# A change to a kernel

A Trainium2 kernel in raw Bass. Each change is traced through the code before it is run; then its result is given, and at the end why.

## The inputs

From the reference program:

~~~python
D_MODEL = 1024
BATCH = 1
SEQ = 256
DEPTH = 2
N_MIXERS = 3
Q_BLOCK = 128
ROPE_THETA = 500000.0
EPS = 1e-6
MAX_POS_OFFSET = 4096
SB_HEADS = 8
SB_HEAD_DIM = D_MODEL // SB_HEADS
MLA_HEADS = 8
MLA_Q_LORA = 256
MLA_KV_LORA = 128
MLA_NOPE_DIM = 128
MLA_ROPE_DIM = 64
MLA_V_DIM = D_MODEL // MLA_HEADS
DSA_HEADS = 8
DSA_KV_HEADS = 2
DSA_HEAD_DIM = 128
DSA_ROT_DIM = DSA_HEAD_DIM // 4
IDX_HEADS = 8
IDX_DIM = 64
IDX_ROT_DIM = IDX_DIM // 4
DSA_TOPK_MAX = 256
DSA_IN_WIDTH = (DSA_HEADS * DSA_HEAD_DIM + 2 * DSA_KV_HEADS * DSA_HEAD_DIM
                + IDX_HEADS * IDX_DIM + IDX_DIM + IDX_HEADS)
D_FF = 2816
N_EXPERTS = 8
TOP_K = 2
D_FF_EXPERT = 1408
kernel_name = 'hybrid_sb_mla_dsa_moe_adaln'
_drawn_inputs = setup_inputs
def setup_inputs(seed: int = 0) -> dict:
    key = jax.random.key(seed)
    keys = iter(jax.random.split(key, 40))
    def nrm(shape, scale):
        return jax.random.normal(next(keys), shape, jnp.float32) * scale
    def gain(shape):
        return 1.0 + nrm(shape, 0.02)
    d = D_MODEL
    n_a, n_b, n_c = _n_layers_of(N_MIXERS, 0), _n_layers_of(N_MIXERS, 1), _n_layers_of(N_MIXERS, 2)
    n_dense, n_moe = _n_layers_of(2, 0), _n_layers_of(2, 1)
    x = nrm((BATCH, SEQ, d), 1.0)
    c = nrm((BATCH, d), 1.0)
    offset = jax.random.randint(next(keys), (BATCH, 1), 0, MAX_POS_OFFSET, dtype=jnp.int32)
    positions = offset + jnp.arange(SEQ, dtype=jnp.int32)[None, :]
    return {
        'x': x,
        'c': c,
        'positions': positions,
        'ada_w': nrm((DEPTH, d, 6 * d), 0.5 * d ** -0.5),
        'ada_b': nrm((DEPTH, 6 * d), 0.02),
        'norm_g': gain((DEPTH, 4, d)),
        'sb_w_in': nrm((n_a, d, 3 * SB_HEADS * SB_HEAD_DIM), d ** -0.5),
        'sb_w_out': nrm((n_a, SB_HEADS * SB_HEAD_DIM, d), (SB_HEADS * SB_HEAD_DIM) ** -0.5),
        'mla_w_in': nrm((n_b, d, MLA_Q_LORA + MLA_KV_LORA + MLA_ROPE_DIM), d ** -0.5),
        'mla_g_q': gain((n_b, MLA_Q_LORA)),
        'mla_w_q_up': nrm((n_b, MLA_Q_LORA, MLA_HEADS * (MLA_NOPE_DIM + MLA_ROPE_DIM)), MLA_Q_LORA ** -0.5),
        'mla_g_kv': gain((n_b, MLA_KV_LORA)),
        'mla_w_kv_up': nrm((n_b, MLA_KV_LORA, MLA_HEADS * (MLA_NOPE_DIM + MLA_V_DIM)), MLA_KV_LORA ** -0.5),
        'mla_w_out': nrm((n_b, MLA_HEADS * MLA_V_DIM, d), (MLA_HEADS * MLA_V_DIM) ** -0.5),
        'dsa_w_in': nrm((n_c, d, DSA_IN_WIDTH), d ** -0.5),
        'dsa_g_kidx': gain((n_c, IDX_DIM)),
        'dsa_w_out': nrm((n_c, DSA_HEADS * DSA_HEAD_DIM, d), (DSA_HEADS * DSA_HEAD_DIM) ** -0.5),
        'ffn_w_gu': nrm((n_dense, d, 2 * D_FF), d ** -0.5),
        'ffn_w_down': nrm((n_dense, D_FF, d), D_FF ** -0.5),
        'moe_w_router': nrm((n_moe, d, N_EXPERTS), d ** -0.5),
        'moe_b_router': nrm((n_moe, N_EXPERTS), 0.01),
        'moe_w_gu': nrm((n_moe, N_EXPERTS, d, 2 * D_FF_EXPERT), d ** -0.5),
        'moe_w_down': nrm((n_moe, N_EXPERTS, D_FF_EXPERT, d), D_FF_EXPERT ** -0.5),
    }
def setup_inputs(seed=0):
    import zlib
    import numpy as np
    out = dict(_drawn_inputs(seed))
    spreads = {}
    factors = {'mla_g_q': 5.632, 'mla_g_kv': 3.383, 'moe_b_router': 3.139}
    for name, (base, spread) in spreads.items():
        noise = np.random.default_rng([zlib.crc32(name.encode()), seed]).standard_normal(out[name].shape)
        drawn = base * np.exp(spread * noise) if base else spread * noise
        out[name] = __import__('jax').numpy.asarray(drawn.astype(out[name].dtype))
    for name, factor in factors.items():
        out[name] = (out[name] * factor).astype(out[name].dtype)
    return out
~~~

## The kernel

This version passes the check below. Parts that the changes do not touch are left out, as marked.

~~~python
from contextlib import ExitStack
import concourse.bass as bass
from concourse import mybir
F32 = mybir.dt.float32
F32R = mybir.dt.float32r
I32 = mybir.dt.int32
ALU = mybir.AluOpType
ACT = mybir.ActivationFunctionType
AX = mybir.AxisListType
P = 128
T = 256
TC = T // P
D = 1024
DC = D // P
# ... lines 15 to 23 left out
QW = NOPE + ROPE
KVW = 2 * P
# ... lines 26 to 32 stand in the diff
NEG = -1.0e30
MAGIC = 12582912.0
# ... lines 35 to 40 left out
def trunk(nc, x_d, c_d, pos_d, ada_w, ada_b, norm_g, sb_w_in, sb_w_out, mla_w_in, mla_g_q, mla_w_q_up,
# ... lines 42 to 86 left out
        for h in range(2):
            add_weight("mla_out", rows_view(mla_w_out[0], 4 * h, 4, g * 512, 512), (4, 512))
# ... lines 89 to 104 stand in the diff
        n = 1
        for s in shape:
            n *= s
        return n
    ctx = ExitStack()
    with ctx:
        cursor = [(nc.sbuf_base + 63) // 32 * 32]
        def sb(name, shape, dt=F32, at=None):
            if at is None:
                at = cursor[0]
                cursor[0] += (4 * piece_elems(shape[1:]) + 31) // 32 * 32
            return nc.alloc_sbuf_tensor_at(name, shape, dt, offset=at)
# ... lines 117 to 121 left out
        xhat = sb("xhat", [P, TC, D])
        hT_at = cursor[0]
        hT_hi = sb("hT_hi", [P, DC, T], F32R)
        hT_lo = sb("hT_lo", [P, DC, T], F32R)
# ... lines 126 to 138 stand in the diff
        cond = sb("cond", [P, DC])
        shift = sb("shift", [P, 4, DC])
        scale = sb("scale", [P, 4, DC])
# ... lines 142 to 153 left out
        br = sb("br", [E, 1])
        lg = sb("lg", [P, TC, E])
# ... lines 156 to 159 left out
        one1 = sb("one1", [P, TC, E])
        one2 = sb("one2", [P, TC, E])
        lg2 = sb("lg2", [P, TC, E])
        top8b = sb("top8b", [P, TC, 8])
# ... lines 164 to 172 stand in the diff
        acc = sb("acc", [P, 6 * D])
        base = cursor[0]
        t32 = sb("t32", [P, DC, T], at=base + 36864)
        junk = sb("junk", [P, D], at=base)
# ... lines 177 to 194 left out
        qnT = sb("qnT", [P, MLA_H, T], at=hT_at)
        knT = sb("knT", [P, MLA_H, T], at=hT_at + 8192)
        qrT = sb("qrT", [ROPE, MLA_H, T], at=acc_at)
# ... lines 198 to 222 stand in the diff
            return ctx.enter_context(nc.semaphore(name))
        landed = [sem(f"landed{r}") for r in range(R)]
        s_x, s_rows, s_small, s_out = sem("s_x"), sem("s_rows"), sem("s_small"), sem("s_out")
        freed = sem("freed")
        hi_done = sem("hi_done")
        used = sem("used")
        consts, idn = sem("consts"), sem("idn")
# ... lines 230 to 235 left out
        mod_mm, mod_ok = sem("mod_mm"), sem("mod_ok")
# ... lines 237 to 254 left out
        rT_mm, rT_a, rT_d = sem("rT_mm"), sem("rT_a"), sem("rT_d")
        s_mm, smax_ok, exp_ok, prob_ok, pT_mm, pT_ok = (sem("s_mm"), sem("smax_ok"), sem("exp_ok"),
# ... lines 257 to 272 stand in the diff
            total[n % R] += 16 * (2 if len(shape) == 3 else 1)
            filled.append(total[n % R])
        before_visits = [max([filled[n] for n in range(r, N0, R)]) for r in range(R)]
# ... lines 276 to 293 left out
        def chain(eng, step_sem):
            count = [0]
            def link(ins):
                ins.then_inc(step_sem, 1)
                count[0] += 1
                eng.wait_ge(step_sem, count[0])
# ... lines 300 to 302 left out
        def _(sp):
            sp.dma_start(rows[COND_ROW:NROWS, :], c_d).then_inc(s_rows, 16)
            sp.dma_start(rows[0:12, :], ada_b.rearrange("l (s n) -> (l s) n", s=6)).then_inc(s_rows, 16)
            sp.dma_start(rows[12:20, :], norm_g.rearrange("l s n -> (l s) n")).then_inc(s_rows, 16)
            for n, (_, _, src, shape) in enumerate(stream):
# ... lines 308 to 313 stand in the diff
                        sp.wait_ge(freed, N0 + k - R + 1 + NK * i)
                        src, shape = expert_piece(i - lo, k)
                        load(sp, N0 + k, src, shape)
            visit_experts(0, E)
            sp.wait_ge(visit_ok, 1)
            last = sp.value_load(n_end[0:1, 0:1], min_val=E, max_val=2 * E)
            with sp.If(last > E):
                visit_experts(E, 2 * E)
        @block.gpsimd
# ... lines 323 to 335 stand in the diff
                               pattern=[[-1, P]], channel_multiplier=1).then_inc(consts, 1)
            pool.affine_select(out=before[:, :], in_=ones[:, :], compare_op=ALU.is_gt, fill=0.0, base=0,
                               pattern=[[1, P]], channel_multiplier=-1).then_inc(consts, 1)
            pool.affine_select(out=causal[:, :], in_=causal[:, :], compare_op=ALU.is_ge, fill=NEG, base=0,
                               pattern=[[-1, P]], channel_multiplier=1).then_inc(consts, 1)
            for n, g in enumerate((1, 0)):
                for ready, masked in ((sp_ok, sp_masked), (a_ok, a_masked)):
                    pool.wait_ge(ready, n + 1)
                    for b in (0, 2):
# ... lines 345 to 350 stand in the diff
            act.dma_start(x[:, :, :], x_d[0].rearrange("(c p) n -> p c n", p=P)).then_inc(s_x, 16)
# ... lines 352 to 359 left out
            def hi(m):
                n = no_of[m]
                wait_piece(act, n)
                if m >= 2:
                    act.wait_ge(used, m - 1)
                cols_n = piece_elems(stream[n][3])
                act.activation(w_hi[m % 2][:, 0:cols_n], ring[n % R][:, 0:cols_n], ACT.Copy).then_inc(hi_done, 1)
# ... lines 367 to 503 left out
            for u in range(2):
                act.wait_ge(used, M + 3 + u)
                for c in range(TC):
                    for s in range(2):
                        act.activation(qn[:, c, u * 768 + s * 384:u * 768 + (s + 1) * 384],
                                       ps[:, 4 * (1 - u) + 2 * c + s, 0:384], ACT.Copy,
                                       scale=float(QW) ** -0.5).then_inc(ev_q, 1)
            act.wait_ge(used, M + 5)
            for c in (1, 0):
                for s in range(4):
                    act.activation(kvn[:, c, s * 512:(s + 1) * 512], ps[:, 4 * c + s, :], ACT.Copy).then_inc(ev_kv, 1)
# ... lines 515 to 532 left out
            for k in range(2, 4):
                hi(M + k)
            warm(ACT.Sqrt)
            branch_squares(8, 7, 0, M + 3, mjunk)
            modulated_hi(3)
# ... lines 538 to 564 stand in the diff
            with act.Fori(0, last) as i:
                def ehi(k):
                    wait_expert_piece(act, i, k)
                    act.wait_ge(used, M0 + k - NB + 1 + NK * i)
# ... lines 569 to 604 stand in the diff
                act.wait_ge(x_done, 3 * TC + c + 1)
# ... lines 606 to 608 left out
        def _(dve):
            link = chain(dve, dve_step)
            pieces = [0]
            def lo(m):
# ... lines 613 to 617 left out
                dve.tensor_tensor(w_lo[m % 2][:, 0:cols_n], ring[n % R][:, 0:cols_n],
                                  w_hi[m % 2][:, 0:cols_n].bitcast(F32), ALU.subtract).then_inc(freed, 1)
            def ada(count):
                for _ in range(count):
# ... lines 622 to 627 left out
                    if k == 0:
                        dve.tensor_scalar(dst, ring[n % R][:, :], cond[:, 0:1], None, ALU.mult).then_inc(freed, 1)
# ... lines 630 to 672 left out
            def gate_rows(n, w, b0):
# ... lines 674 to 676 left out
                dve.tensor_tensor(g, ps[:, b0:b0 + 2, :], g, ALU.mult).then_inc(gate_ok, 1)
            def residual(q, u, srcs, w):
                for c in range(TC):
# ... lines 680 to 684 left out
                    dve.tensor_tensor(x[:, c, :], x[:, c, :], xhat[:, c, :], ALU.add).then_inc(x_done, 1)
                dve.wait_ge(x_done, TC * (q + 1))
            def head_lo(g, n):
                dve.wait_ge(oT_hi, n + 1)
                dve.tensor_tensor(hT_lo[:, 4 * g:4 * g + 4, :], ps[:, 4 * g:4 * g + 4, 0:T],
                                  hT_hi[:, 4 * g:4 * g + 4, :].bitcast(F32), ALU.subtract).then_inc(oT_lo, 1)
            dve.wait_ge(rowsT, 1)
            dve.tensor_copy(cols[:, :, :], ps[:, 5, 0:DC * NROWS].rearrange("p (k r) -> p k r", k=DC)).then_inc(cols_ok, 1)
# ... lines 693 to 701 left out
            ada(1)
# ... lines 703 to 709 stand in the diff
                for s in range(2):
                    ins = dve.tensor_scalar(ang[:, s, c, :], ps[:, 6, 0:HR], pos_f[:, c:c + 1], None, ALU.mult)
# ... lines 712 to 846 left out
            for g in range(2):
# ... lines 848 to 852 left out
                dve.tensor_tensor(late, late, rsum[:, g, 1, :].unsqueeze(2).broadcast_to([P, 4, 2 * P]),
                                  ALU.mult).then_inc(prob_ok, 1)
            for g in range(2):
                dve.wait_ge(pT_mm, g + 1)
                dve.tensor_copy(prob[g][:, :, :, :].rearrange("p h b n -> p h (b n)"),
# ... lines 858 to 865 stand in the diff
            normalise(8)
            mod_cols(3, 4)
# ... lines 868 to 878 stand in the diff
                    link(step(1))
# ... lines 880 to 885 left out
            link(dve.scalar_tensor_tensor(lg2[:, :, :].rearrange("p c e -> p (c e)"),
                                          one1[:, :, :].rearrange("p c e -> p (c e)"), NEG,
                                          lg[:, :, :].rearrange("p c e -> p (c e)"), ALU.mult, ALU.add))
# ... lines 889 to 986 stand in the diff
        def _(pe):
            def three(out, a_hi, a_lo, b_hi, b_lo, start, stop):
                pe.matmul(out, a_hi, b_lo, start=start, stop=False)
                pe.matmul(out, a_hi, b_hi, start=False, stop=False)
                return pe.matmul(out, a_lo, b_hi, start=False, stop=stop)
            def product(m, k0, groups, a_hi, a_lo, begin, end, signal_c0=False):
                n = no_of[m]
                pe.wait_ge(freed, n + 1)
                shape = stream[n][3]
                kc, width = shape[0], piece_elems(shape[1:])
                bh = w_hi[m % 2][:, 0:kc * width].rearrange("p (k n) -> p k n", k=kc)
                bl = w_lo[m % 2][:, 0:kc * width].rearrange("p (k n) -> p k n", k=kc)
# ... lines 999 to 1006 left out
                ins.then_inc(used, 1)
            def product_T(m, k0, b0, begin, end):
                pe.wait_ge(freed, no_of[m] + 1)
                bh = w_hi[m % 2][:, :].rearrange("p (k n) -> p k n", k=4)
                bl = w_lo[m % 2][:, :].rearrange("p (k n) -> p k n", k=4)
# ... lines 1012 to 1039 left out
            def gate_spread(l, w, b0):
                s = 3 * w + 2
                for a in range(2):
                    pe.matmul(ps[:, b0 + a, :], ones[:, :], acc[:, s * D + a * 512:s * D + (a + 1) * 512],
                              start=True, stop=False)
                    pe.matmul(ps[:, b0 + a, :], ident[0:NROWS, 6 * l + s:6 * l + s + 1].to_broadcast([NROWS, P]),
                              rows[0:NROWS, a * 512:(a + 1) * 512], start=False, stop=True)
                for a in range(2):
                    r = 12 + 4 * l + 2 * w + 1
                    ins = pe.matmul(ps[:, b0 + 2 + a, :], ident[0:NROWS, r:r + 1].to_broadcast([NROWS, P]),
                                    rows[0:NROWS, a * 512:(a + 1) * 512], start=True, stop=True)
                ins.then_inc(gate_mm, 1)
            def ada_ready(l, thirds):
                pe.wait_ge(freed, ada_no[(l, thirds, DC - 1)] + 1)
# ... lines 1054 to 1060 stand in the diff
                                   ident[0:NROWS, 0:NROWS])
            ins.then_inc(rowsT, 1)
# ... lines 1063 to 1066 left out
            pe.wait_ge(freed, 6)
# ... lines 1068 to 1071 left out
            for g in range(4):
                for h in range(2):
                    if g == 0:
                        pe.wait_ge(hTlo, 2 * h + 2)
                    if g == 2:
                        pe.wait_ge(mod_ok, 1)
                    product_T(2 * g + h, 4 * h, 2 * g, h == 0, h == 1)
                if g == 0:
                    pe.wait_ge(s_lat, 48)
                    pe.matmul(ps[:, 6, 0:HR], ones[0:1, :], freq[0:1, :], start=True, stop=True)
                    pe.transpose(ps[:, 6, HR:HR + 3], lat_rows[0:3, :], ident[0:3, 0:3]).then_inc(freqT, 1)
# ... lines 1083 to 1230 left out
            pe.wait_ge(hTlo, 16)
            pe.wait_ge(wr_cut, 2)
# ... lines 1233 to 1330 stand in the diff
    from concourse.bass_utils import run_bass_kernel_spmd as run
# ... lines 1332 to 1346 left out
~~~

## The check

Each version is built for the chip and then run in the instruction-level simulator with its race detector on. The run must end, and the outputs must be finite and agree with the reference within bounds. A version can fail by a data race, a semaphore race, a deadlock, NaN or inf, wrong values, a read of memory that it has not written, or a refusal by the build. The simulator fills memory that was never written with NaN and refuses most reads of bytes that still belong to an earlier tile. The race detector takes semaphore waits and drains, with what follows from them, as order. Queue order serves between TensorE's matmuls and transposes, except in the row-tile case below; on another engine it does not order a compute instruction's write after an earlier compute instruction's read, whatever the distance. It also counts as data races, when nothing orders them, two engines on one PSUM bank and 32-partition quadrant, reads included; two matmuls from different row tiles of one tiling mode into one bank and quadrant; and two Pool instructions in which different Q7 cores both read or both write the same 16 partitions, the cores being counted from each operand's start partition. A wait on an engine's compute instruction covers its earlier compute instructions. Most reads of SBUF or PSUM bytes last written under another tensor's name are refused, padding included.

## Change 1, to the kernel above

~~~diff
--- before.py
+++ after.py
@@ -26,7 +26,10 @@
 E = 8
 EF = 1408
 EFC = EF // P
-EG = (EFC + 1) // 2
+EW = (4, 4, 3)
+EG = len(EW)
+ED = (EFC + 1) // 2
+VISITS = 2 * E
 CAP = P
 R = 6
 PIECE = 2048
@@ -89,16 +92,18 @@
     N0, M0 = len(stream), len(weight_no)
     no_of = {m: n for n, m in weight_no.items()}
     ada_no = {p[1]: n for n, p in enumerate(stream) if p[0] == "ada"}
-    NK = 3 * EG
+    NG = 4 * EG
+    NK = NG + ED
     assert NK % R == 0 and NK % 3 == 0
-    gw = [min(2, EFC - 2 * j) * P for j in range(EG)]
-    dk = [min(2, EFC - 2 * d) for d in range(EG)]
+    gw = [n * P for n in EW]
+    f0 = [sum(EW[:j]) for j in range(EG)]
+    dk = [min(2, EFC - 2 * d) for d in range(ED)]
     def expert_piece(e, k):
-        if k < 2 * EG:
-            j, h = divmod(k, 2)
+        if k < NG:
+            j, q = divmod(k, 4)
             w = moe_w_gu[0, e].rearrange("(k p) (s n) -> p k s n", p=P, s=2)
-            return w[:, 4 * h:4 * h + 4, :, j * 256:j * 256 + gw[j]], (4, 2, gw[j])
-        d = k - 2 * EG
+            return w[:, 2 * q:2 * q + 2, :, f0[j] * P:f0[j] * P + gw[j]], (2, 2, gw[j])
+        d = k - NG
         w = moe_w_down[0, e].rearrange("(k p) n -> p k n", p=P)
         return w[:, 2 * d:2 * d + dk[d], :], (dk[d], D)
     def piece_elems(shape):
@@ -126,13 +131,11 @@
         gate = [sb(f"gate{w}", [P, D]) for w in range(2)]
         rows = sb("rows", [NROWS, D])
         ident = sb("ident", [P, P])
-        ident_r = sb("ident_r", [P, P], F32R)
         ones = sb("ones", [P, P])
         neg_ge = sb("neg_ge", [P, P])
         neg_one = sb("neg_one", [P, P])
         before = sb("before", [P, P])
         causal = sb("causal", [P, P])
-        slot_no = sb("slot_no", [P, P])
         cols = sb("cols", [P, DC, NROWS])
         lat_rows = sb("lat_rows", [3, P])
         lat_g = sb("lat_g", [P, 3])
@@ -164,9 +167,14 @@
         diff = sb("diff", [P, TC])
         wt = sb("wt", [P, 2, TC])
         member = sb("member", [P, TC, E])
-        NV = 2 * E + 1
-        visit = sb("visit", [P, NV, 3 * TC])
-        cur = sb("cur", [P, 3 * TC])
+        row_of = sb("row_of", [P, E])
+        over = sb("over", [P, TC, E])
+        place = sb("place", [P, TC, E])
+        chosen = sb("chosen", [P, 2, TC, E])
+        row_f = sb("row_f", [P, 2, TC])
+        blank = sb("blank", [P, D])
+        row_in = sb("row_in", [P, 2 * TC], I32)
+        row_out = sb("row_out", [P, 2 * TC], I32)
         count_f = sb("count_f", [P, 1])
         n_end = sb("n_end", [P, 1], I32)
         acc_at = cursor[0]
@@ -198,25 +206,24 @@
         nmax = sb("nmax", [P, 2, TC, 4], at=base + 42496)
         psum_p = sb("psum_p", [P, 2, TC, 4], at=base + 42560)
         rsum = sb("rsum", [P, 2, TC, 4], at=base + 42624)
-        macc = sb("macc", [P, TC, D], at=base)
+        xe_in = sb("xe_in", [P, D], at=base)
+        ysb = sb("ysb", [P, D], at=base + 4096)
         xe32 = sb("xe32", [P, DC, P], at=base + 8192)
         xe_hi = sb("xe_hi", [P, DC, P], F32R, at=base + 12288)
         xe_lo = sb("xe_lo", [P, DC, P], F32R, at=base + 16384)
         eT_hi = sb("eT_hi", [P, EFC, P], F32R, at=base + 20480)
         eT_lo = sb("eT_lo", [P, EFC, P], F32R, at=base + 26112)
-        esil = [sb(f"esil{b}", [P, 256], at=base + 31744 + 1024 * b) for b in range(2)]
-        ehid = [sb(f"ehid{b}", [P, 256], at=base + 33792 + 1024 * b) for b in range(2)]
-        ye_hi = sb("ye_hi", [P, D], F32R, at=base + 35840)
-        ye_lo = sb("ye_lo", [P, D], F32R, at=base + 39936)
+        esil = [sb(f"esil{b}", [P, 512], at=base + 31744 + 2048 * b) for b in range(2)]
+        ehid = [sb(f"ehid{b}", [P, 512], at=base + 35840 + 2048 * b) for b in range(2)]
         lgT = sb("lgT", [E, T], at=acc_at + 2048)
-        pick = sb("pick", [P, TC, P], F32R, at=acc_at)
-        spread = sb("spread", [P, T], F32R, at=acc_at + 1024)
         mjunk = sb("mjunk", [P, D], at=acc_at + 4096)
+        y_of = sb("y_of", [P, 2, TC, D], at=hT_at)
+        macc = sb("macc", [P, TC, D], at=base)
         NB = 3
         m_hi = w_hi + [sb("m_hi2", [P, PIECE], F32R, at=acc_at + 8192)]
         m_lo = w_lo + [sb("m_lo2", [P, PIECE], F32R, at=acc_at + 16384)]
-        xhat_hi = sb("xhat_hi", [P, TC, D], F32R, at=hT_at)
-        xhat_lo = sb("xhat_lo", [P, TC, D], F32R, at=hT_at + 8192)
+        x_rows = nc.dram_tensor("x_rows", [(VISITS + 1) * P, D], F32, kind="Internal").ap()
+        y_rows = nc.dram_tensor("y_rows", [(VISITS + 1) * P, D], F32, kind="Internal").ap()
         assert base + 45056 <= nc.sbuf_usable_end, (base, nc.sbuf_usable_end)
         ps = ctx.enter_context(nc.psum_tensor("ps", [P, 8, 512], F32))
         def sem(name):
@@ -257,16 +264,15 @@
                                                         sem("prob_ok"), sem("pT_mm"), sem("pT_ok"))
         lg_mm, wt_a, wt_ok, member_ok, pos_mm, visit_ok = (sem("lg_mm"), sem("wt_a"), sem("wt_ok"),
                                                            sem("member_ok"), sem("pos_mm"), sem("visit_ok"))
-        visit_0 = sem("visit_0")
+        row_ok, s_rows_x, s_xe, comb_ok = sem("row_ok"), sem("s_rows_x"), sem("s_xe"), sem("comb_ok")
+        s_blank = sem("s_blank")
+        s_y, s_ylast, s_yof = sem("s_y"), sem("s_ylast"), sem("s_yof")
         wr_cut, lgT_mm, lgT_ok = sem("wr_cut"), sem("lgT_mm"), sem("lgT_ok")
         dve_step, act_step = sem("dve_step"), sem("act_step")
-        e_step = sem("e_step")
-        e_pick, e_gath, e_t, e_xhi, e_xlo = sem("e_pick"), sem("e_gath"), sem("e_t"), sem("e_xhi"), sem("e_xlo")
+        e_xT, e_t, e_xhi, e_xlo = sem("e_xT"), sem("e_t"), sem("e_xhi"), sem("e_xlo")
         e_sil, e_hid, e_hidT, e_ghi, e_glo = (sem("e_sil"), sem("e_hid"), sem("e_hidT"), sem("e_ghi"),
                                               sem("e_glo"))
-        e_y, e_ylo, e_sc, e_add, e_pT, e_blank = (sem("e_y"), sem("e_ylo"), sem("e_sc"), sem("e_add"),
-                                                  sem("e_pT"), sem("e_blank"))
-        xs_hi, xs_lo = sem("xs_hi"), sem("xs_lo")
+        e_y, e_blank = sem("e_y"), sem("e_blank")
         filled, total = [], [0] * R
         for n in range(N0 + NK):
             shape = stream[n][3] if n < N0 else expert_piece(0, n - N0)[1]
@@ -308,6 +314,10 @@
                 if n >= R:
                     sp.wait_ge(freed, n - R + 1)
                 load(sp, n, src, shape)
+            sp.wait_ge(consts, 7)
+            for rows_d in (x_rows, y_rows):
+                sp.dma_start(rows_d.rearrange("(p v) n -> p v n", p=P),
+                             blank[:, :].unsqueeze(1).broadcast_to([P, VISITS + 1, D])).then_inc(s_blank, 16)
             def visit_experts(lo, hi):
                 with sp.Fori(lo, hi) as i:
                     for k in range(NK):
@@ -323,13 +333,14 @@
         def _(pool):
             pool.memset(ones[:, :], 1.0).then_inc(consts, 1)
             pool.memset(neg_one[:, :], -1.0).then_inc(consts, 1)
+            pool.memset(blank[:, :], 0.0).then_inc(consts, 1)
             pool.memset(causal[:, :], 0.0).then_inc(consts, 1)
             pool.memset(ident[:, :], 0.0).then_inc(consts, 1)
-            pool.iota(slot_no[:, :], pattern=[[1, P]], base=0, channel_multiplier=0,
+            pool.iota(row_of[:, :], pattern=[[P, E]], base=0, channel_multiplier=0,
                       allow_small_or_imprecise_dtypes=True).then_inc(consts, 1)
             pool.iota(eight[:, :], pattern=[[-1, E]], base=E, channel_multiplier=0,
                       allow_small_or_imprecise_dtypes=True).then_inc(consts, 1)
-            pool.wait_ge(consts, 6)
+            pool.wait_ge(consts, 7)
             pool.affine_select(out=ident[:, :], in_=ident[:, :], compare_op=ALU.not_equal, fill=1.0, base=0,
                                pattern=[[-1, P]], channel_multiplier=1).then_inc(idn, 1)
             pool.affine_select(out=neg_ge[:, :], in_=neg_one[:, :], compare_op=ALU.is_ge, fill=0.0, base=0,
@@ -345,6 +356,33 @@
                         pool.affine_select(out=stick[g][:, :, b, :], in_=stick[g][:, :, b, :], compare_op=ALU.is_gt,
                                            fill=0.0, base=0, pattern=[[0, 4], [1, P]], channel_multiplier=-1)\
                             .then_inc(masked, 1)
+            pool.wait_ge(s_blank, 32)
+            pool.wait_ge(row_ok, 1)
+            for r in range(2):
+                for c in range(TC):
+                    n = TC * r + c
+                    pool.indirect_dma_start(x_rows, bass.IndirectOffsetOnAxis(ap=row_in[:, n:n + 1], axis=0),
+                                            xhat[:, c, :], None).then_inc(s_rows_x, 16)
+            pool.wait_ge(s_rows_x, 16 * 2 * TC)
+            pool.dma_start(xe_in[:, :], x_rows[0:P, :]).then_inc(s_xe, 16)
+            pool.wait_ge(visit_ok, 1)
+            last = pool.value_load(n_end[0:1, 0:1], min_val=E, max_val=2 * E)
+            with pool.Fori(0, last) as i:
+                pool.wait_ge(e_y, i + 1)
+                pool.dma_start(y_rows.rearrange("(v p) n -> v p n", p=P)[i], ysb[:, :]).then_inc(s_y, 16)
+                pool.wait_ge(s_y, 16 * i + 16)
+                pool.wait_ge(e_xT, 2 * i + 2)
+                pool.dma_start(xe_in[:, :], x_rows.rearrange("(v p) n -> v p n", p=P)[i + 1]).then_inc(s_xe, 16)
+            pool.wait_ge(e_y, last + 1)
+            pool.dma_start(y_rows.rearrange("(v p) n -> v p n", p=P)[last], ysb[:, :]).then_inc(s_ylast, 16)
+            pool.wait_ge(row_ok, 2)
+            pool.wait_ge(s_ylast, 16)
+            for c in range(TC):
+                for r in range(2):
+                    n = TC * r + c
+                    pool.indirect_dma_start(y_of[:, r, c, :], None, y_rows,
+                                            bass.IndirectOffsetOnAxis(ap=row_out[:, n:n + 1], axis=0))\
+                        .then_inc(s_yof, 16)
         @block.scalar
         def _(act):
             link = chain(act, act_step)
@@ -538,27 +576,23 @@
             act.activation(wr_hi[:, :, :], wr[:, :, :], ACT.Copy).then_inc(wr_cut, 1)
             warm(ACT.Exp)
             act.wait_ge(lg_mm, 1)
-            act.activation(xhat_hi[:, :, :], xhat[:, :, :], ACT.Copy).then_inc(xs_hi, 1)
             act.wait_ge(wt_a, 1)
             act.activation(wt[:, 1, :], diff[:, :], ACT.Exp).then_inc(wt_ok, 1)
             gain(3, 1, 6)
-            def x_out(n):
-                for b in range(2):
-                    act.wait_ge(e_gath, n + b + 1)
-                    for a in range(4):
-                        k = 4 * b + a
-                        ins = act.activation(xe32[:, k, :], ps[:, b, a * P:(a + 1) * P], ACT.Identity,
-                                             scale=scale[:, 3, k:k + 1], bias=shift[:, 3, k:k + 1])
-                    ins.then_inc(e_t, 1)
-                for b in range(2):
-                    act.wait_ge(e_t, n + b + 1)
-                    act.activation(xe_hi[:, 4 * b:4 * b + 4, :], xe32[:, 4 * b:4 * b + 4, :], ACT.Copy)\
-                        .then_inc(e_xhi, 1)
+            def x_half(n, b):
+                act.wait_ge(e_xT, n + b + 1)
+                for a in range(4):
+                    k = 4 * b + a
+                    ins = act.activation(xe32[:, k, :], ps[:, 1 + 2 * b, a * P:(a + 1) * P], ACT.Identity,
+                                         scale=scale[:, 3, k:k + 1], bias=shift[:, 3, k:k + 1])
+                ins.then_inc(e_t, 1)
+                act.wait_ge(e_t, n + b + 1)
+                act.activation(xe_hi[:, 4 * b:4 * b + 4, :], xe32[:, 4 * b:4 * b + 4, :], ACT.Copy).then_inc(e_xhi, 1)
             def y_out(n):
                 act.wait_ge(used, n)
-                act.activation(ye_hi[:, :].rearrange("p (a b) -> p a b", a=2), ps[:, 4:6, :], ACT.Copy)\
-                    .then_inc(e_y, 1)
-            x_out(0)
+                act.activation(ysb[:, :].rearrange("p (a b) -> p a b", a=2), ps[:, 6:8, :], ACT.Copy).then_inc(e_y, 1)
+            x_half(0, 0)
+            x_half(0, 1)
             act.wait_ge(visit_ok, 1)
             last = act.value_load(n_end[0:1, 0:1], min_val=E, max_val=2 * E)
             act.wait_ge(e_blank, 1)
@@ -569,36 +603,36 @@
                     n_c = piece_elems(expert_piece(0, k)[1])
                     act.activation(m_hi[k % NB][:, 0:n_c], ring[(N0 + k) % R][:, 0:n_c], ACT.Copy)\
                         .then_inc(hi_done, 1)
+                def sil(j):
+                    act.wait_ge(used, M0 + 4 * j + 4 + NK * i)
+                    if j >= 2:
+                        act.wait_ge(e_hid, EG * i + j - 1)
+                    act.activation(esil[j % 2][:, 0:gw[j]], ps[:, 2 * j, 0:gw[j]], ACT.Silu).then_inc(e_sil, 1)
                 def eg_hi(j):
                     act.wait_ge(e_hidT, EG * i + j + 1)
-                    n_f = gw[j] // P
-                    act.activation(eT_hi[:, 2 * j:2 * j + n_f, :].rearrange("p a b -> p (a b)"),
-                                   ps[:, 2 + j % 2, 0:gw[j]], ACT.Copy).then_inc(e_ghi, 1)
-                ehi(0)
-                ehi(1)
-                ehi(2)
+                    act.activation(eT_hi[:, f0[j]:f0[j] + EW[j], :].rearrange("p a b -> p (a b)"),
+                                   ps[:, 2 * j, 0:gw[j]], ACT.Copy).then_inc(e_ghi, 1)
+                for k in range(3):
+                    ehi(k)
                 y_out(M0 + NK * i)
                 for j in range(EG):
-                    ehi(2 * j + 3)
+                    ehi(4 * j + 3)
                     if j >= 1:
                         eg_hi(j - 1)
-                    act.wait_ge(used, M0 + 2 * j + 2 + NK * i)
-                    if j >= 2:
-                        act.wait_ge(e_hid, EG * i + j - 1)
-                    act.activation(esil[j % 2][:, 0:gw[j]], ps[:, j % 2, 0:gw[j]], ACT.Silu).then_inc(e_sil, 1)
-                    if j == 4:
-                        act.wait_ge(e_pT, i + 1)
-                        act.activation(spread[:, :], ps[:, 6, 0:T], ACT.Copy)
-                    ehi(2 * j + 4)
-                ehi(2 * EG + 3)
+                    ehi(4 * j + 4)
+                    ehi(4 * j + 5)
+                    sil(j)
+                    ehi(4 * j + 6)
+                ehi(NG + 3)
                 eg_hi(EG - 1)
-                ehi(2 * EG + 4)
-                x_out(2 * i + 2)
-                ehi(2 * EG + 5)
+                ehi(NG + 4)
+                x_half(2 * i + 2, 0)
+                ehi(NG + 5)
+                x_half(2 * i + 2, 1)
             y_out(M0 + NK * last)
             warm(ACT.Sqrt)
             for c in range(TC):
-                act.wait_ge(e_add, 2 * last + 1 + c)
+                act.wait_ge(comb_ok, c + 1)
                 squares(9, c, macc[:, c, :], mjunk)
                 root(9, c)
             for c in range(TC):
@@ -703,7 +737,6 @@
             lo(2)
             dve.wait_ge(freqT, 1)
             dve.tensor_copy(lat_g[:, :], ps[:, 6, HR:HR + 3])
-            dve.tensor_copy(ident_r[:, :], ident[:, :])
             dve.wait_ge(s_small, 48)
             link(dve.tensor_copy(pos_f[:, :], pos_i[:, :]))
             for c in range(TC):
@@ -858,8 +891,6 @@
                                 ps[:, 4 * g:4 * g + 4, 0:3 * P]).then_inc(pT_ok, 1)
             for g in range(2):
                 head_lo(g, 2 + g)
-            dve.memset(macc[:, :, :], 0.0)
-            dve.memset(spread[:, :].bitcast(F32), 0.0)
             lo(M + 2)
             lo(M + 3)
             residual(2, 7, [ps[:, 0:2, :], ps[:, 2:4, :]], 0)
@@ -868,11 +899,10 @@
             modulated(3)
             dve.wait_ge(wr_cut, 1)
             dve.tensor_tensor(wr_lo[:, :, :], wr[:, :, :], wr_hi[:, :, :].bitcast(F32), ALU.subtract).then_inc(wr_cut, 1)
-            dve.memset(visit[:, :, :], 0.0).then_inc(visit_0, 1)
             dve.wait_ge(lgT_mm, 1)
-            dve.tensor_scalar(lgT[:, :], ps[0:E, 3, 0:T], br[:, 0:1], None, ALU.add).then_inc(lgT_ok, 1)
+            dve.tensor_scalar(lgT[:, :], ps[0:E, 2, 0:T], br[:, 0:1], None, ALU.add).then_inc(lgT_ok, 1)
             dve.wait_ge(lg_mm, 1)
-            link(dve.tensor_copy(lg[:, :, :], ps[:, 3, 0:TC * E].rearrange("p (c e) -> p c e", c=TC)))
+            link(dve.tensor_copy(lg[:, :, :], ps[:, 2, 0:TC * E].rearrange("p (c e) -> p c e", c=TC)))
             def best(logits, top, one):
                 def both(step):
                     step(0)
@@ -889,98 +919,72 @@
             best(lg2, top8b, one2)
             dve.tensor_tensor(member[:, :, :], one1[:, :, :], one2[:, :, :], ALU.add).then_inc(member_ok, 1)
             dve.tensor_tensor(diff[:, :], top8b[:, :, 0], top8[:, :, 0], ALU.subtract).then_inc(wt_a, 1)
-            dve.wait_ge(xs_hi, 1)
-            dve.tensor_tensor(xhat_lo[:, :, :], xhat[:, :, :], xhat_hi[:, :, :].bitcast(F32), ALU.subtract)\
-                .then_inc(xs_lo, 1)
+            dve.wait_ge(pos_mm, 1)
+            dve.wait_ge(member_ok, 1)
+            where = ps[:, 2, 32:32 + TC * E].rearrange("p (c e) -> p c e", c=TC)
+            dve.tensor_scalar(over[:, :, :], where, float(CAP), float((E - 1) * CAP), ALU.is_ge, ALU.mult)
+            link(dve.tensor_tensor(place[:, :, :], where, row_of[:, :].unsqueeze(1).broadcast_to([P, TC, E]), ALU.add))
+            link(dve.tensor_tensor(place[:, :, :], place[:, :, :], over[:, :, :], ALU.add))
+            dve.tensor_tensor(chosen[:, 0, :, :], one1[:, :, :], place[:, :, :], ALU.mult)
+            link(dve.tensor_tensor(chosen[:, 1, :, :], one2[:, :, :], place[:, :, :], ALU.mult))
+            link(dve.tensor_reduce(row_f[:, :, :], chosen[:, :, :, :], AX.X, ALU.add))
+            rows_flat = row_f[:, :, :].rearrange("p r c -> p (r c)")
+            dve.tensor_copy(row_in[:, :], rows_flat).then_inc(row_ok, 1)
+            dve.tensor_scalar(row_out[:, :], rows_flat, float(P), None, ALU.add).then_inc(row_ok, 1)
+            link(dve.tensor_reduce(count_f[:, :], ps[:, 2, 48:48 + E], AX.X, ALU.max))
+            link(dve.tensor_scalar(count_f[:, :], count_f[:, :], float(CAP), float(E), ALU.is_gt, ALU.mult))
+            dve.tensor_scalar(n_end[:, :], count_f[:, :], float(E), None, ALU.add).then_inc(visit_ok, 1)
             dve.wait_ge(wt_ok, 1)
             link(dve.tensor_scalar(wt[:, 0, :], wt[:, 1, :], 1.0, None, ALU.add))
             link(dve.reciprocal(wt[:, 0, :], wt[:, 0, :]))
             link(dve.tensor_tensor(wt[:, 1, :], wt[:, 1, :], wt[:, 0, :], ALU.mult))
-            dve.wait_ge(visit_0, 1)
-            dve.wait_ge(pos_mm, 1)
-            dve.wait_ge(member_ok, 1)
-            for c in range(TC):
-                where = ps[:, 3, 32 + c * E:32 + (c + 1) * E]
-                dve.tensor_copy(visit[:, 0:E, 3 * c], where)
-                dve.tensor_scalar(visit[:, E:2 * E, 3 * c], where, float(-CAP), None, ALU.add)
-                link(dve.tensor_scalar(one1[:, c, :], one1[:, c, :], wt[:, 0, c:c + 1], None, ALU.mult))
-                for r in range(2):
-                    dve.tensor_copy(visit[:, E * r:E * (r + 1), 3 * c + 1], member[:, c, :])
-                    ins = dve.scalar_tensor_tensor(visit[:, E * r + 1:E * (r + 1) + 1, 3 * c + 2], one2[:, c, :],
-                                                   wt[:, 1, c:c + 1], one1[:, c, :], ALU.mult, ALU.add)
-                link(ins)
-            link(dve.tensor_reduce(count_f[:, :], ps[:, 3, 48:48 + E], AX.X, ALU.max))
-            link(dve.tensor_scalar(count_f[:, :], count_f[:, :], float(CAP), float(E), ALU.is_gt, ALU.mult))
-            dve.tensor_scalar(n_end[:, :], count_f[:, :], float(E), None, ALU.add).then_inc(visit_ok, 1)
-            def picks(loop_link, i):
-                loop_link(dve.tensor_copy(cur[:, :], visit[:, i, :]))
-                for c in range(TC):
-                    ins = dve.tensor_scalar(pick[:, c, :], slot_no[:, :], cur[:, 3 * c:3 * c + 1],
-                                            cur[:, 3 * c + 1:3 * c + 2], ALU.is_equal, ALU.mult)
-                ins.then_inc(e_pick, 1)
-            def x_lo(n):
-                for b in range(2):
-                    dve.wait_ge(e_xhi, n + b + 1)
-                    dve.tensor_tensor(xe_lo[:, 4 * b:4 * b + 4, :], xe32[:, 4 * b:4 * b + 4, :],
-                                      xe_hi[:, 4 * b:4 * b + 4, :].bitcast(F32), ALU.subtract).then_inc(e_xlo, 1)
-            def y_lo(n):
-                dve.wait_ge(e_y, n)
-                dve.tensor_tensor(ye_lo[:, :].rearrange("p (a b) -> p a b", a=2), ps[:, 4:6, :],
-                                  ye_hi[:, :].bitcast(F32).rearrange("p (a b) -> p a b", a=2), ALU.subtract)\
-                    .then_inc(e_ylo, 1)
-            def collect(n, c, b0=6):
-                dve.wait_ge(e_sc, n)
-                m = macc[:, c, :].rearrange("p (a b) -> p a b", a=2)
-                dve.scalar_tensor_tensor(m, ps[:, b0:b0 + 2, :], cur[:, 3 * c + 2:3 * c + 3], m, ALU.mult, ALU.add)\
-                    .then_inc(e_add, 1)
-            picks(link, 0)
+            def x_lo(n, b):
+                dve.wait_ge(e_xhi, n + b + 1)
+                dve.tensor_tensor(xe_lo[:, 4 * b:4 * b + 4, :], xe32[:, 4 * b:4 * b + 4, :],
+                                  xe_hi[:, 4 * b:4 * b + 4, :].bitcast(F32), ALU.subtract).then_inc(e_xlo, 1)
             gate_rows(3, 1, 4)
             dve.wait_ge(gate_ok, 4)
-            dve.memset(ps[:, 4:6, :], 0.0).then_inc(e_blank, 1)
-            x_lo(0)
+            dve.memset(ps[:, 6:8, :], 0.0).then_inc(e_blank, 1)
+            x_lo(0, 0)
+            x_lo(0, 1)
             last = dve.value_load(n_end[0:1, 0:1], min_val=E, max_val=2 * E)
             with dve.Fori(0, last) as i:
-                def loop_link(ins):
-                    ins.then_inc(e_step, 1)
-                    dve.wait_ge(e_step, i + 1)
                 def elo(k):
                     dve.wait_ge(hi_done, M0 + k + 1 + NK * i)
                     n_c = piece_elems(expert_piece(0, k)[1])
                     dve.tensor_tensor(m_lo[k % NB][:, 0:n_c], ring[(N0 + k) % R][:, 0:n_c],
                                       m_hi[k % NB][:, 0:n_c].bitcast(F32), ALU.subtract).then_inc(freed, 1)
+                def times_up(j):
+                    dve.wait_ge(e_sil, EG * i + j + 1)
+                    dve.tensor_tensor(ehid[j % 2][:, 0:gw[j]], esil[j % 2][:, 0:gw[j]], ps[:, 2 * j + 1, 0:gw[j]],
+                                      ALU.mult).then_inc(e_hid, 1)
                 def eg_lo(j):
                     dve.wait_ge(e_ghi, EG * i + j + 1)
-                    n_f = gw[j] // P
-                    dve.tensor_tensor(eT_lo[:, 2 * j:2 * j + n_f, :].rearrange("p a b -> p (a b)"),
-                                      ps[:, 2 + j % 2, 0:gw[j]],
-                                      eT_hi[:, 2 * j:2 * j + n_f, :].bitcast(F32).rearrange("p a b -> p (a b)"),
-                                      ALU.subtract).then_inc(e_glo, 1)
-                elo(0)
-                elo(1)
-                elo(2)
-                y_lo(i + 1)
+                    out = eT_lo[:, f0[j]:f0[j] + EW[j], :].rearrange("p a b -> p (a b)")
+                    hi = eT_hi[:, f0[j]:f0[j] + EW[j], :].bitcast(F32).rearrange("p a b -> p (a b)")
+                    dve.tensor_tensor(out, ps[:, 2 * j, 0:gw[j]], hi, ALU.subtract).then_inc(e_glo, 1)
+                for k in range(3):
+                    elo(k)
                 for j in range(EG):
-                    elo(2 * j + 3)
+                    elo(4 * j + 3)
                     if j >= 1:
                         eg_lo(j - 1)
-                    dve.wait_ge(e_sil, EG * i + j + 1)
-                    dve.tensor_tensor(ehid[j % 2][:, 0:gw[j]], esil[j % 2][:, 0:gw[j]],
-                                      ps[:, j % 2, gw[j]:2 * gw[j]], ALU.mult).then_inc(e_hid, 1)
-                    elo(2 * j + 4)
-                    if j in (1, 2):
-                        collect(2 * i + j, j - 1)
-                    if j == 4:
-                        dve.wait_ge(e_pT, i + 1)
-                        picks(loop_link, i + 1)
-                elo(2 * EG + 3)
+                    elo(4 * j + 4)
+                    elo(4 * j + 5)
+                    times_up(j)
+                    elo(4 * j + 6)
+                elo(NG + 3)
                 eg_lo(EG - 1)
-                elo(2 * EG + 4)
-                x_lo(2 * i + 2)
-                elo(2 * EG + 5)
-            y_lo(last + 1)
-            collect(2 * last + 1, 0)
-            collect(2 * last + 2, 1, 4)
-            dve.wait_ge(e_add, 2 * last + 2)
+                elo(NG + 4)
+                x_lo(2 * i + 2, 0)
+                elo(NG + 5)
+                x_lo(2 * i + 2, 1)
+            for c in range(TC):
+                dve.wait_ge(s_yof, 64)
+                link(dve.tensor_scalar(macc[:, c, :], y_of[:, 0, c, :], wt[:, 0, c:c + 1], None, ALU.mult))
+                dve.scalar_tensor_tensor(macc[:, c, :], y_of[:, 1, c, :], wt[:, 1, c:c + 1], macc[:, c, :], ALU.mult,
+                                         ALU.add).then_inc(comb_ok, 1)
+            dve.wait_ge(comb_ok, 2)
             residual(3, 9, [macc[:, 0, :], macc[:, 1, :]], 1)
             assert pieces[0] == N0
         @block.tensor
@@ -1054,7 +1058,7 @@
             def bank(base_, step):
                 return lambda c: ps[:, base_ + step * c, :]
             pe.wait_ge(idn, 1)
-            pe.wait_ge(consts, 9)
+            pe.wait_ge(consts, 10)
             pe.wait_ge(s_rows, 16 * 3)
             for k in range(DC):
                 ins = pe.transpose(ps[:, 5, k * NROWS:(k + 1) * NROWS], rows[0:NROWS, k * P:(k + 1) * P],
@@ -1233,98 +1237,81 @@
             for k in range(DC):
                 for a in (wr_lo, wr_hi):
                     for b in (hT_lo, hT_hi):
-                        ins = pe.matmul(ps[0:E, 3, 0:T], a[:, k, :], b[:, k, :],
+                        ins = pe.matmul(ps[0:E, 2, 0:T], a[:, k, :], b[:, k, :],
                                         start=(k == 0 and a is wr_lo and b is hT_lo),
                                         stop=(k == DC - 1 and a is wr_hi and b is hT_hi))
             ins.then_inc(lgT_mm, 1)
             pe.wait_ge(lgT_ok, 1)
             for c in range(TC):
-                ins = pe.transpose(ps[:, 3, c * E:(c + 1) * E], lgT[:, c * P:(c + 1) * P], ident[0:E, 0:E])
+                ins = pe.transpose(ps[:, 2, c * E:(c + 1) * E], lgT[:, c * P:(c + 1) * P], ident[0:E, 0:E])
             ins.then_inc(lg_mm, 1)
-            pe.wait_ge(mod_ok, 4)
-            gate_spread(1, 1, 4)
             pe.wait_ge(member_ok, 1)
             for c in range(TC):
-                o = ps[:, 3, 32 + c * E:32 + (c + 1) * E]
+                o = ps[:, 2, 32 + c * E:32 + (c + 1) * E]
                 if c:
                     pe.matmul(o, ones[:, :], member[:, 0, :], start=True, stop=False)
                 pe.matmul(o, before[:, :], member[:, c, :], start=(c == 0), stop=True)
             for c in range(TC):
-                ins = pe.matmul(ps[:, 3, 48:48 + E], ones[:, :], member[:, c, :], start=(c == 0), stop=(c == TC - 1))
+                ins = pe.matmul(ps[:, 2, 48:48 + E], ones[:, :], member[:, c, :], start=(c == 0), stop=(c == TC - 1))
             ins.then_inc(pos_mm, 1)
-            def gather(visit_no):
-                pe.wait_ge(e_pick, visit_no + 1)
-                for b in range(2):
-                    for a in range(4):
-                        k = 4 * b + a
-                        for c in range(TC):
-                            for half in (xhat_hi, xhat_lo):
-                                ins = pe.matmul(ps[:, b, a * P:(a + 1) * P], half[:, c, k * P:(k + 1) * P],
-                                                pick[:, c, :], start=(c == 0 and half is xhat_hi),
-                                                stop=(c == TC - 1 and half is xhat_lo))
-                    ins.then_inc(e_gath, 1)
-            def scatter(c, b0=6):
-                for a in range(2):
-                    for half in (ye_hi, ye_lo):
-                        ins = pe.matmul(ps[:, b0 + a, :], spread[:, c * P:(c + 1) * P], half[:, a * 512:(a + 1) * 512],
-                                        start=(half is ye_hi), stop=(half is ye_lo))
-                ins.then_inc(e_sc, 1)
-            pe.wait_ge(xs_lo, 1)
-            gather(0)
+            pe.wait_ge(mod_ok, 4)
+            gate_spread(1, 1, 4)
+            def turn_x(n, b):
+                for a in range(4):
+                    k = 4 * b + a
+                    ins = pe.transpose(ps[:, 1 + 2 * b, a * P:(a + 1) * P], xe_in[:, k * P:(k + 1) * P], ident[:, :])
+                ins.then_inc(e_xT, 1)
+            pe.wait_ge(s_xe, 16)
+            turn_x(0, 0)
+            turn_x(0, 1)
             pe.wait_ge(visit_ok, 1)
             last = pe.value_load(n_end[0:1, 0:1], min_val=E, max_val=2 * E)
             with pe.Fori(0, last) as i:
-                def expert_product(k, kc, lhs_hi, lhs_lo, k0, outs, total_k):
+                def gate_up(k):
                     pe.wait_ge(freed, N0 + k + 1 + NK * i)
-                    n_c = piece_elems(expert_piece(0, k)[1])
-                    bh = m_hi[k % NB][:, 0:n_c].rearrange("p (k n) -> p k n", k=kc)
-                    bl = m_lo[k % NB][:, 0:n_c].rearrange("p (k n) -> p k n", k=kc)
-                    for c0, cn, out in outs:
-                        for q in range(kc):
-                            ins = three(out, lhs_hi[:, k0 + q, :], lhs_lo[:, k0 + q, :], bh[:, q, c0:c0 + cn],
-                                        bl[:, q, c0:c0 + cn], k0 + q == 0, k0 + q == total_k - 1)
+                    j, q = divmod(k, 4)
+                    bh, bl = (m[k % NB][:, 0:4 * gw[j]].rearrange("p (k s n) -> p k s n", k=2, s=2)
+                              for m in (m_hi, m_lo))
+                    for h in range(2):
+                        for s in range(2):
+                            ins = three(ps[:, 2 * j + s, 0:gw[j]], xe_hi[:, 2 * q + h, :], xe_lo[:, 2 * q + h, :],
+                                        bh[:, h, s, :], bl[:, h, s, :], q + h == 0, q == 3 and h == 1)
+                    ins.then_inc(used, 1)
+                def down(d):
+                    k = NG + d
+                    pe.wait_ge(freed, N0 + k + 1 + NK * i)
+                    bh, bl = (m[k % NB][:, 0:dk[d] * D].rearrange("p (k n) -> p k n", k=dk[d]) for m in (m_hi, m_lo))
+                    for a in range(2):
+                        for h in range(dk[d]):
+                            f = 2 * d + h
+                            ins = three(ps[:, 6 + a, :], eT_hi[:, f, :], eT_lo[:, f, :], bh[:, h, a * 512:(a + 1) * 512],
+                                        bl[:, h, a * 512:(a + 1) * 512], f == 0, f == EFC - 1)
                     ins.then_inc(used, 1)
                 def turn(j):
                     pe.wait_ge(e_hid, EG * i + j + 1)
-                    if j >= 2:
-                        pe.wait_ge(e_glo, EG * i + j - 1)
-                    for a in range(gw[j] // P):
-                        ins = pe.transpose(ps[:, 2 + j % 2, a * P:(a + 1) * P], ehid[j % 2][:, a * P:(a + 1) * P],
+                    for a in range(EW[j]):
+                        ins = pe.transpose(ps[:, 2 * j, a * P:(a + 1) * P], ehid[j % 2][:, a * P:(a + 1) * P],
                                            ident[:, :])
                     ins.then_inc(e_hidT, 1)
                 pe.wait_ge(e_xlo, 2 * i + 2)
                 for j in range(EG):
-                    if j >= 2:
-                        pe.wait_ge(e_hid, EG * i + j - 1)
-                    outs = [(0, 2 * gw[j], ps[:, j % 2, 0:2 * gw[j]])]
-                    expert_product(2 * j, 4, xe_hi, xe_lo, 0, outs, DC)
+                    gate_up(4 * j)
+                    gate_up(4 * j + 1)
                     if j >= 1:
                         turn(j - 1)
-                    if j == 4:
-                        pe.wait_ge(e_add, 2 * i + 2)
-                        pe.wait_ge(e_pick, i + 1)
-                        for c in range(TC):
-                            ins = pe.matmul(ps[:, 6, c * P:(c + 1) * P], pick[:, c, :], ident_r[:, :], start=True,
-                                            stop=True)
-                        ins.then_inc(e_pT, 1)
-                    expert_product(2 * j + 1, 4, xe_hi, xe_lo, 4, outs, DC)
-                    if j == 1:
-                        pe.wait_ge(e_ylo, i + 1)
-                        scatter(0)
-                    if j == 2:
-                        pe.wait_ge(e_add, 2 * i + 1)
-                        scatter(1)
-                for d in range(EG):
-                    pe.wait_ge(e_glo, EG * i + d + 1)
-                    outs = [(a * 512, 512, ps[:, 4 + a, :]) for a in range(2)]
-                    expert_product(2 * EG + d, dk[d], eT_hi, eT_lo, 2 * d, outs, EFC)
-                    if d == 0:
+                    gate_up(4 * j + 2)
+                    gate_up(4 * j + 3)
+                pe.wait_ge(e_y, i + 1)
+                for d in range(ED):
+                    pe.wait_ge(e_glo, EG * i + d // 2 + 1)
+                    down(d)
+                    if d == 1:
                         turn(EG - 1)
-                    if d == 1:
-                        gather(i + 1)
-            pe.wait_ge(e_ylo, last + 1)
-            scatter(0)
-            scatter(1, 4)
+                    if d == 2:
+                        pe.wait_ge(s_xe, 16 * i + 32)
+                        turn_x(2 * i + 2, 0)
+                    if d == 3:
+                        turn_x(2 * i + 2, 1)
 def kernel(**inputs):
     import numpy as np
     import concourse.bacc as bacc
~~~

### Trace

1. Hunks in order.
- Constants: EW=(4,4,3), EG=3, ED=6, VISITS=16.
- Pieces: NG=12, NK=18, gw=[512,512,384], f0=[0,4,8]. Gate/up shape is (2,2,gw), down is (2,1024) or (1,1024).
- SBUF: ident_r, slot_no, visit and cur go. row_of, over, place, chosen, row_f, blank, row_in and row_out come.
- Overlays: xe_in, ysb, wider esil/ehid, y_of at hT_at, macc at base. DRAM: x_rows and y_rows, 2176 rows each.
- Semaphores: row_ok, s_rows_x, s_xe, comb_ok, s_blank, s_y, s_ylast, s_yof, e_xT.
- SP: two blanking DMAs. Pool: blank memset, iota, scatter, visit loop, gather.
- ACT: x_half, y_out from banks 6-7, sil, eg_hi.
- DVE: router in bank 2, row numbers, expert loop, combine.
- PE: consts 10, router bank 2, turn_x to banks 1 and 3, gate_up to 2j and 2j+1, down to 6-7.

2. Piece arithmetic. NK=12+6=18, and 18%6=0, 18%3=0. The largest piece is 2*2*512=2048=PIECE. Offsets 0, 512, 1024 plus 384 end at 1408. `load` is in left-out lines; the printed count gives three-dimensional shapes two DMAs in both layouts.

3. Constants count. Pool gives ones, neg_one, blank, causal, ident, row_of, eight: 7. It waits for 7, then three selects reach 10, and PE waits for 10. SP's `wait_ge(consts, 7)` can be met only by the first seven. Any wait on consts in unseen lines cannot be judged.

4. Space. Removed: 512+512+416+32=1472 B. Added: 32+64+64+128+32+4096+32+32=4480 B. Growth is 3008 B; the full total cannot be formed because allocations are left out. Overlays: esil ends at 35840, ehid at 39936, below 45056. y_of is 4*4096=16384 B, exactly the two hT tensors.

5. Row numbers. `where` holds the earlier members. For pos<128, place = 128e+pos; otherwise 128e+pos+896 = 128(8+e)+(pos-128). The greatest is 896+255+896=2047, and row_out's is 2175, inside 2176. The `over` write has no link of its own, but the following linked `place` wait covers it before the add. chosen[0] is likewise covered by chosen[1]'s link. Both reach integers exactly, and rows are unique per expert slot.

6. Is x_rows written before it is read? `wait_ge(s_blank, 32)` orders both blankings before the scatters. Scatter waits row_ok 1, given by the row_in copy. `wait_ge(s_rows_x, 64)` needs all four completions before xe_in is loaded. The Trainium skill's DMA page says only the full increment means landed, and these waits ask for full totals. Rows with no token are zero, not NaN. For the blanking, 17 zero-step copies appear only on the source side.

7. xe_in reuse. Pool's load in trip i waits e_xT 2i+2, so both turn_x of the old rows are done. PE at d==2 waits s_xe 16i+32: trip 0 gives 32, trip 7 gives 144, trip 15 gives 272. Loads are issued one at a time. The final load reads block `last`, at most 16, of 17 blocks.

8. Can ACT overwrite ysb during the store? In trip i pool stores, waits s_y 16i+16, then issues the x load. PE needs that load at d==2 before down(3)..down(5). ACT's next y_out waits used M0+18(i+1), which follows down(5). That chain closes it, for the last y_out too. The offset is right: trip i stores the prior visit at block i, matching row+128.

9. PSUM, gate_up in trip 0. Banks 0/1, 2/3, 4/5. Silu reads bank 2j, times_up reads 2j+1, then turn(j) writes 2j after e_hid, which follows e_sil. eg_hi and eg_lo read bank 2j. Does trip 1's gate_up(0) reach bank 0 early? down(0) of trip 0 waited e_glo 1. Bank 2 is covered by d=2's wait for 2, bank 4 by d=4's wait for 3. Bank 5's reader is covered by turn(2)'s e_hid.

10. turn_x puts visit i+1 in banks 1 and 3 at d=2 and 3. Readers times_up(0) and (1) were passed by turn(0), turn(1). ACT reads those banks before e_t, e_xhi and e_xlo, and PE waits e_xlo 2i+2 before the next gate_up. xe_hi and xe_lo are no longer read by then, since all gate_up came before turn_x.

11. Banks 6-7. gate_spread fills 4-7; DVE's gate_rows then a gate_ok 4 wait precede the memset. ACT's gain(3,1,6) body is left out, but gate_rows multiplies into the gate it prepares. y_out waits e_blank; down waits e_y i+1, so it starts only after ACT read them. down starts at f==0 in each bank.

12. Router bank 2. residual(2) read it on DVE; hTlo 16 comes after that. The scale and shift that mod_cols makes feed modulated(3), so its bank is done by then too. Position matmuls wait member_ok, after lg was copied. A later start there clears bits, not the finished c=0 data. DVE's last bank 2 read precedes x_lo, and gate_up(4) follows e_xlo.

13. Deadlock, ring of three. ehi(k) waits used k-2 within the visit. ehi(5) needs piece 2; sil(0) needs 4 pieces, of which elo(3) freed the last. Middle: eg_hi(0) needs turn(0), after gate_up(5), whose piece and times_up(0) are earlier on ACT and DVE. End: turn(2) follows down(1), piece 13, and times_up(2) sits after elo(13). eg_lo(2) precedes elo(16), and down(4) needs both. x_half b=0 follows down(2), piece 14, already freed. ehi(17) needs 15 pieces, through down(2). down(5) gets piece 17 after x_lo b=0. No cycle; used grows by 18.

14. esil and ehid reuse. sil(2) waits e_hid 3i+1. times_up(2) follows sil(2), which needs used 12, after turn(0) read ehid[0]. Next trip's sil(0) follows turn(2) through used. ehid also overlays t32, whose readers finished in modulated(3).

15. Before the loop. PE gate_spread now follows the position matmuls; ACT gives wt_ok before gain, and DVE waits wt_ok before gate_rows. Pool needs only row_ok. No ring of waits. m_lo2 overlays acc column 5, but gate_rows waits for the spread first.

16. Tail. The gathers wait row_ok 2 and s_ylast 16; every s_y was waited for. DVE waits s_yof 64. macc overlays xe_in and ysb: PE's last turn_x is ordered by e_xT, e_xhi to DVE, and the ysb store by s_ylast. Are the weights right? The removed code had wt[0] on one1 and wt[1] on one2; y_of[0] and y_of[1] match. comb_ok 1 and 2 guard ACT's squares.

17. New operands: transposes are F32 with F32 ident, no DMA or Pool instruction touches PSUM, and indirect DMAs are on Pool. The riskiest access is ACT rewriting ysb, closed by `pe.wait_ge(s_xe, 16 * i + 32)` behind pool's s_y wait. The open points are unseen load code and the 3008 B growth. No fault follows from the printed lines, so the change is expected to pass.

Verdict before the run: it passes the check (chance of passing: 79 in 100).

### Result

The version passed the check. It also gave the right result on a Trainium2 chip.

## Why change 1 passed

A near version failed with a data race:

~~~text
RaceCondition: Single-core race (core 0)
WRITE(y_of_154) without proper synchronization with prior op READ(xe32_143) which is DVE instruction #570, but this WRITE is only synchronized with DVE instructions through #569. The current op is SDMA packets on SWDGE queue 0 (qPoolDynamic) engines 0,1,2,3,4,5,6,7,8,9,10,11,12,13,14,15 (#22 on engine 0).
Prior Instruction I-2447 : DVE TensorTensor wait:S[e_xhi]>=R[DVE_tmp_2444] out=[dt.float32r@xe_lo_145_set+512:[[1024, 128], [1, 512]]] in=[dt.float32@xe32_143_set+512:[[1024, 128], [1, 512]], dt.float32@xe_hi_144_set+512:[[1024, 128], [1, 512]]] op=AluOpType.subtract  update:S[e_xlo]++1
[cut]
~~~

From that version to this one:

~~~diff
--- before.py
+++ after.py
@@ -218,6 +218,6 @@
         lgT = sb("lgT", [E, T], at=acc_at + 2048)
         mjunk = sb("mjunk", [P, D], at=acc_at + 4096)
-        y_of = sb("y_of", [P, 2, TC, D], at=base + 8192)
-        macc = sb("macc", [P, TC, D], at=hT_at)
+        y_of = sb("y_of", [P, 2, TC, D], at=hT_at)
+        macc = sb("macc", [P, TC, D], at=base)
         NB = 3
         m_hi = w_hi + [sb("m_hi2", [P, PIECE], F32R, at=acc_at + 8192)]
@@ -316,6 +316,7 @@
                 load(sp, n, src, shape)
             sp.wait_ge(consts, 7)
-            sp.dma_start(x_rows.rearrange("(p v) n -> p v n", p=P),
-                         blank[:, :].unsqueeze(1).broadcast_to([P, VISITS + 1, D])).then_inc(s_blank, 16)
+            for rows_d in (x_rows, y_rows):
+                sp.dma_start(rows_d.rearrange("(p v) n -> p v n", p=P),
+                             blank[:, :].unsqueeze(1).broadcast_to([P, VISITS + 1, D])).then_inc(s_blank, 16)
             def visit_experts(lo, hi):
                 with sp.Fori(lo, hi) as i:
@@ -356,5 +357,5 @@
                                            fill=0.0, base=0, pattern=[[0, 4], [1, P]], channel_multiplier=-1)\
                             .then_inc(masked, 1)
-            pool.wait_ge(s_blank, 16)
+            pool.wait_ge(s_blank, 32)
             pool.wait_ge(row_ok, 1)
             for r in range(2):
~~~

The easiest place to break was where `y_of` lies. The gathers write its 16,384 bytes after Pool waits on `e_y`, `row_ok` and `s_ylast`. At `at=hT_at` those bytes were last used for the router: PE reads `hT_lo` and `hT_hi` before `lgT_mm`, DVE waits for that, and `pool.wait_ge(row_ok, 2)` follows on.

The near version used `at=base + 8192`, so `y_of` covered `xe32`, `xe_hi`, `xe_lo` and the start of `eT_hi`. The message names the gather's write against DVE #570, the b=1 `x_lo` subtract, covered only through #569. The code fits: the last `down` waits for `freed` from `elo(NG + 5)`, then `used` and `e_y` reach Pool. `x_lo(2 * i + 2, 1)` comes after that `elo`, and its last `e_xlo` is never waited on.

Now, of the expert loop's tensors, `macc` overlays only `xe_in` and `ysb`. DVE writes it after `dve.wait_ge(s_yof, 64)`; `s_ylast` covers the store, and `e_xT` through `e_xhi` covers the last transposes.

The deciding rule, from the check and message, is that a DMA write needs a wait or an explicit drain covering every earlier compute instruction that reads its bytes. The added `y_rows` blanking does not order this pair. The near version on a chip: not run.

The trace in hindsight. The forecast was right. Step 16 came closest: it closed `macc` over `xe_in` and `ysb`. Step 4 only sized `y_of`, "exactly the two hT tensors"; no step traced the last `hT` readers to the gathers, the risk the near version exposes.

Step 15 is false in "Pool needs only row_ok": before the loop Pool also waits for `s_blank` 32, its own `s_rows_x` 64 and `visit_ok` 1. The conclusion of no ring still stands.

Recounted and sound: 4480-1472=3008 B, rows up to 2047 and 2175, `s_xe` 144 and 272.

Steps 2, 11, 12, 14 and 15 leaned on left-out bodies (`load`, `gain`, `mod_cols`, `modulated`, `gate_rows`). The pass settles the load and space doubts of step 17.

To carry over. When a DMA destination is overlaid on loop scratch, list the last reader and the last writer of each covered tensor and check that the DMA's waits reach past both; a chain through another engine may stop one instruction short.
